# A change to a kernel

A Trainium2 kernel in raw Bass. Each change is traced through the code before it is run; then its result is given, and at the end why.

## The inputs

From the reference program:

~~~python
D_MODEL = 1024
BATCH = 1
SEQ = 256
DEPTH = 2
HEAD_DIM = 64
N_HEAD_SLOTS = D_MODEL // HEAD_DIM
MIX_WIDTH = N_HEAD_SLOTS * HEAD_DIM
HEADS_PER_MIXER = N_HEAD_SLOTS // 2
KV_HEADS = 2
GROUP = HEADS_PER_MIXER // KV_HEADS
HQ = HEADS_PER_MIXER * HEAD_DIM
KVW = KV_HEADS * HEAD_DIM
Q_BLOCK = 128
NSA_CMP_LEN = 32
NSA_CMP_STRIDE = 16
NSA_SEL_LEN = 64
NSA_SEL_TOP = 8
NSA_WINDOW = 512
NSA_FORCE = 1e4
SWA_WINDOW = 128
MOBA_BLOCK = 256
MOBA_TOP = 3
MOBA_Q_CHUNK = 32
REL_BUCKETS = 32
REL_MAX_DIST = 128
D_FF = ((8 * D_MODEL // 3 + 255) // 256) * 256
RMS_EPS = 1e-6
NEG = -1e30
AB_WIDTH = HQ + 6 * KVW + 3 * HEADS_PER_MIXER + HQ + 2 * KVW
CD_WIDTH = HQ + 2 * KVW + 3 * HQ
N_EVEN = (DEPTH + 1) // 2
N_ODD = DEPTH // 2
DEPTH_2 = 1
MIX_WIDTH_2 = D_MODEL
D_CONV = MIX_WIDTH_2 // 2
D_SSM = MIX_WIDTH_2 - D_CONV
CONV_HEAD_DIM = 64
CONV_HEADS = D_CONV // CONV_HEAD_DIM
CONV_WIDTH = 3
SSM_GROUP_CH = 16
SSM_GROUPS = D_SSM // SSM_GROUP_CH
SSM_STATE = 64
N_MOD = 9
def setup_inputs(seed=0):
    out = dict(first_inputs(seed))
    for name, value in second_inputs(seed + 1).items():
        if name != "x":
            out[name + "_2"] = value
    return out
def setup_inputs(seed=0):
    import zlib
    import numpy as np
    out = dict(_drawn_inputs(seed))
    spreads = {}
    factors = {'swa_sinks': 8.0,
     'b_mod_2': 3.171,
     'ffn1_norm_2': 8.0,
     'mix_norm_2': 3.829,
     'lambda_re_2': 64.0,
     'lambda_im_2': 29.6,
     'log_dt_2': 40.12,
     'ssm_b_re_2': 42.832,
     'ssm_b_im_2': 39.384,
     'ssm_c_re_2': 44.232,
     'ssm_c_im_2': 34.904,
     'glu_b_2': 56.613,
     'out_norm_conv_2': 35.513,
     'out_norm_ssm_2': 32.341,
     'ffn2_norm_2': 8.0}
    for name, (base, spread) in spreads.items():
        noise = np.random.default_rng([zlib.crc32(name.encode()), seed]).standard_normal(out[name].shape)
        drawn = base * np.exp(spread * noise) if base else spread * noise
        out[name] = __import__('jax').numpy.asarray(drawn.astype(out[name].dtype))
    for name, factor in factors.items():
        out[name] = (out[name] * factor).astype(out[name].dtype)
    return out
~~~

## The kernel

This version passes the check below. Parts that the changes do not touch are left out, as marked.

~~~python
import math
from contextlib import ExitStack
import numpy as np
import concourse.bass as bass
from concourse import mybir
NEG = -1e30
RAW, HL, AHEAD = 5, 6, 4
COLS, HALF = 2048, 1024
WORK0, NWORK = 4, 4
WIDE = ("f3",)
LNEXP = "natural_log_exp_and_others"
def small_items():
# ... lines 13 to 25 left out
def stream_plan():
    def mods(first, n):
        return [("mod", 2 * first + i) for i in range(2 * n)]
# ... lines 29 to 60 left out
    def up(self, *events, by=1):
        self.n += by
        for ev in events:
            self.value[ev] = self.n
        return self.sem, by
    def at(self, event):
        return self.sem, self.value.get(event, 1) if Tally.counting else self.value[event]
    def now(self):
        return self.sem, self.n
# ... lines 70 to 75 left out
    def wait_ge(self, sem, v):
        if v > self.met.get(id(sem), 0):
            self.met[id(sem)] = v
            self.e.wait_ge(sem, v)
class Banks:
# ... lines 81 to 84 left out
        self.idle, self.bank, self.before, self.holder = list(range(self.n)), {}, {}, {}
    def take(self, key):
        i = self.idle.pop(0)
        self.bank[key], self.before[key], self.holder[i] = i, self.holder.get(i), key
        return i
    def give(self, key):
        self.idle.append(self.bank[key])
class Walk:
# ... lines 93 to 114 left out
    def weight(self, key, half, ahead=AHEAD):
        j = self.where[key]
        n = self.at_unit[j, half]
        if self.plan[j][0] == "raw":
            return self.catch_up(n)
        return self.catch_up(n, self.place[min(self.order[j, half] + ahead, len(self.place) - 1)] - n)
# ... lines 121 to 129 left out
        for _ in range(n):
# ... lines 131 to 133 left out
    def mods(self, col, ahead=2):
        last = max(i for i, p in enumerate(self.plan) if p[0] == "mod" and 2 * p[1] < col)
        return self.catch_up(self.at_unit[last, 1], ahead)
def build(nc, xT, small, vecs, ssm, consts, firsts, WS, scratch, gates_out, out):
# ... lines 138 to 140 left out
    O = mybir.AluOpType
    F = mybir.ActivationFunctionType
# ... lines 143 to 151 left out
    with ctx:
        def sb(name, shape, dt=fp32):
            return ctx.enter_context(nc.sbuf_tensor(name, shape, dt))
        def tally(name):
            return Tally(nc, ctx, name)
        PS = ctx.enter_context(nc.psum_tensor("PS", [128, 8, 512], fp32))
# ... lines 158 to 162 left out
        X = sb("X", [128, 2, 1024])
        TMP = sb("TMP", [128, 8, 256])
        SQ = sb("SQ", [128, 8, 256])
        HB = sb("HB", [128, 2, 8, 256], f32r)
        HH, HLo = HB[:, 0], HB[:, 1]
# ... lines 168 to 171 left out
        MV = sb("MV", [128, 168])
        AV = sb("AV", [128, 8])
# ... lines 174 to 177 left out
        HDH = sb("HDH", [128, 3, 256], f32r)
        HDL = sb("HDL", [128, 3, 256], f32r)
        FB = sb("FB", [128, 1024])
        SC = sb("SC", [128, 13312])
        eps = sb("eps", [128, 2])
        NR = sb("NR", [128, 20])
        kint = sb("kint", [128, 16], i32)
        P, A, D, G = tally("pe_done"), tally("act_done"), tally("dve_done"), tally("pool_done")
# ... lines 186 to 192 left out
        banks = Banks(NWORK)
        HF, SIL = [FB[:, o:o + 512].rearrange("p (a n) -> p a n", a=2) for o in (0, 512)]
        def S(n):
            o, w = so[n]
            return SM[:, o:o + w]
        def C(n):
            o, w = co[n]
            return CN[:, o:o + w]
        def FI(n):
            return SC[:, 10752 + fo[n][0]:10752 + fo[n][0] + fo[n][1]]
        def bank(key):
            return PS[:, WORK0 + banks.bank[key], :]
        def acc_tile(n):
            return PS[:, n // 2, (n % 2) * 256:(n % 2) * 256 + 256]
        def acc_rows(qt):
# ... lines 208 to 219 stand in the diff
        def o_head(b, pr, half, q0):
            c = (pr % 2) * 256
            return PS[half * 64:half * 64 + 64, b + pr // 2, c + q0:c + 256]
# ... lines 223 to 239 left out
        sqf = flat(SQ[:, :, :])
# ... lines 241 to 251 left out
        gy = [flat(TMP[:, 4 * qt:4 * qt + 4, :]) for qt in range(2)]
        dg = RS[:, 2, :].rearrange("p (q n) -> p q n", q=2)
        v0_, v_, z_, q_, r_n = [NR[:, 2 * i:2 * i + 2] for i in range(5)]
        h_, x_ = NR[:, 12:16], NR[:, 16:20]
        first_halves = {t: [((t, "in", j) if t[0] == "f" else (t, j), h) for j in range(2) for h in range(2)]
# ... lines 257 to 315 left out
        def pe(e):
# ... lines 317 to 320 left out
            def mm(o, l, r, start, stop):
                return e.matmul(o, l, r, start=start, stop=stop, skip_group_check=True)
            def freed(key):
                return D.at(("free", key)) if ("free", key) in D.value else A.at(("free", key))
            def take(key):
                i = banks.take(key)
                last = banks.before[key]
                if last is not None and last[0] != "idle":
                    w.wait_ge(*freed(last))
                return PS[:, WORK0 + i, :]
            def busy_wide(n, src=HH):
                idle[0] += 1
                key = ("idle", idle[0])
                ps = take(key)
                for i in range(n):
                    mm(ps[:, :], src[:, 0, 0:128], flat(src[:, 0:2, :]), True, True)
                banks.give(key)
# ... lines 338 to 345 left out
            def mods(col):
                walk.mods(col)
            def weight(key, half):
                walk.weight(key, half)
                w.wait_ge(*D.at(("lo", order[where[key], half])))
                return split(key, half)
            def used(key, half):
                walk.done(key, half)
                return "unit", order[where[key], half]
# ... lines 355 to 360 left out
            def linear_fm(key, src, tag, kt, nt, prs=None):
                for pr in prs or range(nt // 2):
                    ps = take((key, pr))
                    for h in range(2):
                        half, t = (2 * pr + h) * 2 // nt, (2 * pr + h) % (nt // 2)
                        wt = [x.rearrange("p (t k n) -> p t k n", t=nt // 2, k=kt) for x in weight(key, half)]
# ... lines 367 to 381 left out
            def keys_values(key, between=()):
                ps = take((key, 0))
                wt = [x.rearrange("p (k n) -> p k n", k=8) for x in weight(key, 0)]
# ... lines 385 to 389 left out
                wt = [x.rearrange("p (k n) -> p k n", k=8) for x in weight(key, 1)]
                linear_tm(lambda qt: ps[:, 256 + qt * 128:384 + qt * 128], key, 1, range(8), wt, False, True)
                banks.give((key, 0))
            def values_only(key, between=()):
                ps = take((key, 0))
                for half in range(2):
                    for f, g in between if half else ():
                        f(g)
                    wt = [x.rearrange("p (k n) -> p k n", k=4) for x in weight(key, half)]
# ... lines 399 to 413 left out
            def linear_out(name, ks):
                for k in ks:
                    key = (name, k // 2)
                    wt = weight(key, k % 2)
# ... lines 418 to 425 left out
            def modulate(tag, sc, fill=(0, 0, 0, 0)):
                mods(sc + 8)
                if tag != "ab":
                    busy_wide(fill[0])
                    w.wait_ge(*D.at(("gy", tag, 3)))
# ... lines 431 to 440 left out
                for qt in range(2):
                    if qt and tag != "ab":
                        busy_wide(fill[2])
                    ps = take(("rb", tag, qt))
                    w.wait_ge(*D.at(("dg", tag, qt)))
                    mm(ps[:, 0:128], nones[:, :], dg[:, qt, :], True, True).then_inc(*P.up(("rb", tag, qt)))
# ... lines 447 to 470 stand in the diff
                               k == 7)
                            i = mm(pair[g][:, 0:256], wt[g][1][:, k, :], HH[:, k, :], False, k == 7)
                        else:
                            i = mm3(pair[g][:, g * 256:(g + 1) * 256], [x[:, k, :] for x in wt[g]], H2[k], k,
                                    g == 0 and k == 0, k == 7, tag)
                        if k == 7:
                            i.then_inc(*P.up(("in", tag, j, g), used(key, g)))
# ... lines 478 to 487 left out
                def last_down(j, qt, h, done):
                    w.wait_ge(*D.at(("hdl", tag, j)))
# ... lines 490 to 525 left out
            def values(tag, U_, p):
# ... lines 527 to 530 left out
                steps = [(n, kt) for n in range(0, nh, 2) for kt in range(nk)]
# ... lines 532 to 540 left out
            def out_half(name, ks, qt, gives=1, begins=0):
                def half_ready(k):
                    wt = weight((name, k // 2), k % 2)
# ... lines 544 to 549 left out
                for k in ks[:-2] if ends else ks:
                    wt = half_ready(k)
# ... lines 552 to 665 left out
            out_half("abo", (1, 2, 3), 0)
            out_half("abo", (4, 5), 0)
# ... lines 668 to 674 stand in the diff
            for i in range(6):
                linear_fm(("cd", i), H2, "cd", 8, 2)
# ... lines 677 to 732 left out
            values("cd", CD, 2)
            out_half("cdo", (4, 5), 1, 0, 4)
# ... lines 735 to 741 stand in the diff
                    ps = take(("turn", n, c))
                    w.wait_ge(*D.at(("bb", n)))
# ... lines 744 to 748 left out
            def lags(j):
                if j == 11:
                    ps = take("kk")
                    w.wait_ge(*D.at(("cl", 2)))
                    for i in range(16):
                        o = ps[32 * (i % 4):32 * (i % 4) + 32, i // 4 * 96:i // 4 * 96 + 96]
                        for c in range(2):
                            x = mm(o, BB[0][:, c, i, :], CL[:, c, i, 0:3, :], i < 4 and c == 0, c == 1)
# ... lines 757 to 763 stand in the diff
                for b in (0, 1):
                    take(("drive", b))
# ... lines 766 to 817 left out
            ps = take(("xs", "ssmy"))
            for k in (0, 2):
                total(ps, k, "ssmy", k == 0, k == 2)
# ... lines 821 to 827 stand in the diff
            walk = Walk(plan, units, where, order)
            def fn(o, a, f, **k):
                return e.activation(o, a, f, **k)
            def high(us):
                for j, h in us:
                    if plan[j][0] == "w":
                        s = order[j, h]
                        w.wait_ge(*loaded(j))
                        if s >= HL:
                            w.wait_ge(*P.at(("unit", s - HL)))
                        fn(HI[:, s % HL, :], raw_half(j, h), F.Copy).then_inc(*A.up(("hi", s)))
            def use(key, half, ahead=AHEAD):
                high(walk.weight(key, half, ahead))
                walk.done(key, half)
            def root(tag, slot):
                r, z = RS[:, slot, :], RS[:, 3, :]
                w.wait_ge(*P.at(("sum", tag)))
                fn(z, bank(("xs", tag))[:, 0:256], F.Ln, bias=eps[:, 0:1]).then_inc(*A.up())
                w.wait_ge(*A.now())
                fn(r, z, F.Exp, scale=-0.5).then_inc(*A.up(("rexp", tag)))
            def row_sums(tag, qt):
                w.wait_ge(*A.now())
                for h in range(2):
                    c = slice(h * 512, h * 512 + 512)
                    w.wait_ge(*(XIN.at("in") if tag == "ab" else D.at(("x", tag, qt, h))))
                    fn(junk(tag, qt)[:, c], X[:, qt, c], F.Square, scale=1.0 / 32,
                       accum_out=x_[:, 2 * qt + h:2 * qt + h + 1]).then_inc(*A.up(("s", tag, qt, h)))
            def first_root(tag, qt, parts_):
                w.wait_ge(*A.now())
                w.wait_ge(*D.at(("v0", tag, qt)))
                fn(z_[:, qt:qt + 1], parts_[:, 2 * qt + 1:2 * qt + 2], F.Ln, bias=v0_[:, qt:qt + 1]).then_inc(*A.up())
                w.wait_ge(*A.now())
                fn(r_n[:, qt:qt + 1], z_[:, qt:qt + 1], F.Exp, scale=-0.5).then_inc(*A.up(("rexp", tag, qt)))
            def spread(tag):
                for qt in range(2):
                    w.wait_ge(*P.at(("rb", tag, qt)))
                    fn(RS[:, 3, qt * 128:qt * 128 + 128], bank(("rb", tag, qt))[:, 0:128], F.Copy) \
                        .then_inc(*A.up(("free", ("rb", tag, qt))))
            def roots(tag):
                for qt in range(2):
                    row_sums(tag, qt)
                    first_root(tag, qt, x_)
            def modulate(tag, sh, sc):
                high(walk.mods(sc + 8))
                if tag != "ab":
                    next_weights(tag, 3)
                    spread(tag)
                for k in range(8):
                    w.wait_ge(*D.at(("tmp", tag, k)))
                    fn(HH[:, k, :], TMP[:, k, :], F.Identity, bias=MV[:, sh + k:sh + k + 1]) \
# ... lines 878 to 883 stand in the diff
                parts(tag, 2 * i, PS[:, i, :].rearrange("p (a b) -> p a b", a=2))
            def evacuate(key, dst, ev, scale=1.0):
                w.wait_ge(*P.at(("lin", key, 0)))
                fn(dst, bank((key, 0)), F.Copy, scale=scale).then_inc(*A.up(("free", (key, 0)), ev))
            def keys_values(key, dst, ev):
                ps = bank((key, 0))
                w.wait_ge(*P.at(("lin", key, 1)))
                fn(FMT[:, 12, :], ps[:, 0:256], F.Copy).then_inc(*A.up())
                fn(VT[:, :, dst:dst + 128], ps[:, 256:512].rearrange("p (q n) -> p q n", q=2), F.Copy) \
                    .then_inc(*A.up(("free", (key, 0)), ev))
            def values(key, dst, ev):
                w.wait_ge(*P.at(("lin", key, 1)))
                fn(VT[:, :, dst:dst + 256], bank((key, 0)).rearrange("p (q n) -> p q n", q=2), F.Copy) \
                    .then_inc(*A.up(("free", (key, 0)), ev))
# ... lines 898 to 901 left out
            def bank_square(tag, name, b):
                w.wait_ge(*P.at(("acc", name, b)))
                fn(junk(tag, b // 2)[:, b % 2 * 512:b % 2 * 512 + 512], PS[:, b, :], F.Square, scale=1.0 / 32,
                   accum_out=h_[:, b:b + 1]).then_inc(*A.up(("s", tag + "y", b // 2, b % 2)))
            def add_normed(tag, name, early):
# ... lines 907 to 919 left out
            def linear_out(name, ks, beyond=0):
                for i, k in enumerate(ks):
                    use((name, k // 2), k % 2, min(AHEAD, 7 - (i if len(ks) == 8 else k) + beyond))
            def next_weights(tag, n):
# ... lines 924 to 953 stand in the diff
                        fn(SIL[:, j % 2, :], bank((key, 0))[:, 0:256], F.Silu).then_inc(*A.up(("sil", tag, j)))
                    if j == 21:
                        e.preload_act_table_set(LNEXP)
                    w.wait_ge(*D.at(("hf", tag, j)))
                    if j > 2:
                        w.wait_ge(*P.at(("down", tag, j - 3)))
                    fn(HDH[:, j % 3, :], HF[:, j % 2, :], F.Copy).then_inc(*A.up(("hdh", tag, j)))
# ... lines 961 to 965 left out
            def moved(tag, i):
# ... lines 967 to 969 left out
                fn(p_slot(tag, i), bank(("t", tag, i)), F.Copy).then_inc(*A.up(("free", ("t", tag, i))))
# ... lines 971 to 1041 left out
                    exps("ab", i, *AB[i])
# ... lines 1043 to 1056 left out
            use(("abo", 0), 1)
            for i in (2, 3):
                w.wait_ge(*P.at(("v", "ab", 11 + 2 * i)))
# ... lines 1060 to 1067 stand in the diff
                    fn(s1, r_, F.Sin, scale=0.5).then_inc(*A.up("sin"))
                    fn(c1, r_, F.Abs).then_inc(*A.up("abs"))
                    w.wait_ge(*D.at("cosarg"))
# ... lines 1071 to 1078 left out
            def stick_scores(g):
# ... lines 1080 to 1083 left out
                fn(af, af, F.Exp, scale=-1.0).then_inc(*A.up())
                w.wait_ge(*A.now())
                fn(af, af, F.Ln, bias=1.0).then_inc(*A.up(("sl", g)))
# ... lines 1087 to 1128 left out
            out_parts("cdo", 0)
            out_parts("cdo", 1)
            w.wait_ge(*C2IN.at("cond"))
# ... lines 1132 to 1139 stand in the diff
                    w.wait_ge(*P.at(("turn", n, c)))
# ... lines 1141 to 1147 stand in the diff
                if j == 12:
                    w.wait_ge(*P.at("kk"))
                    w.wait_ge(*G.at("kt0"))
                    for b in range(4):
                        rows = slice(32 * b, 32 * b + 32)
# ... lines 1153 to 1160 stand in the diff
            for n in range(2):
                use(("in2", n), 0)
                use(("in2", n), 1)
                w.wait_ge(*P.at(("lin", ("in2", n), 0)))
                fn(U4[:, 2 * n:2 * n + 2].rearrange("p t j m -> p t m j"),
                   bank((("in2", n), 0)).rearrange("p (t m j) -> p t m j", t=2, j=4), F.Copy) \
                    .then_inc(*A.up(("free", (("in2", n), 0)), "u" if n else "u0"))
# ... lines 1168 to 1189 left out
            for pr in range(2):
                use(("glu", 0), pr)
                w.wait_ge(*P.at(("lin", ("glu", 0), pr)))
                for h in range(2):
                    j = 2 * pr + h
                    fn(Y[:, j, :], bank((("glu", 0), pr))[:, h * 256:(h + 1) * 256], F.Sigmoid,
                       bias=S("glub")[:, j:j + 1]).then_inc(*A.up(("sig", j), ("free", (("glu", 0), pr))))
# ... lines 1197 to 1200 left out
            for j in range(4):
                w.wait_ge(*D.at(("yn", j)))
                w.wait_ge(*P.at(("lin", ("glu", 0), 1)))
# ... lines 1204 to 1211 stand in the diff
            w = Waits(e)
            walk = Walk(plan, units, where, order)
# ... lines 1214 to 1223 left out
            def low(us):
                for j, h in us:
                    if plan[j][0] == "mod":
                        gemv(j, plan[j][1], h)
                    elif plan[j][0] == "w":
                        s = order[j, h]
                        w.wait_ge(*A.at(("hi", s)))
                        e.tensor_tensor(LO[:, s % HL, :], raw_half(j, h), HI[:, s % HL, :].bitcast(fp32),
                                        O.subtract).then_inc(*D.up(("lo", s)))
            def use(key, half, ahead=AHEAD):
                low(walk.weight(key, half, ahead))
                walk.done(key, half)
            def mods(col):
                low(walk.mods(col))
# ... lines 1238 to 1240 left out
                e.scalar_tensor_tensor(q, ps[:, 0:256], 1e-6, r, O.add, O.mult).then_inc(*D.up(("free", ("xs", tag))))
# ... lines 1242 to 1247 left out
            def mean(tag, qt, parts_, hs=(0, 1)):
                for h in hs:
                    w.wait_ge(*A.at(("s", tag, qt, h)))
                    p = parts_[:, 2 * qt + h:2 * qt + h + 1]
                    if h == 0:
                        e.tensor_scalar(v0_[:, qt:qt + 1], p, 1e-6, None, O.add).then_inc(*D.up(("v0", tag, qt)))
                    else:
                        w.wait_ge(*D.at(("v0", tag, qt)))
                        e.tensor_tensor(v_[:, qt:qt + 1], v0_[:, qt:qt + 1], p, O.add).then_inc(*D.up())
            def row_root(tag, qt):
                v, q, r = [x[:, qt:qt + 1] for x in (v_, q_, r_n)]
                w.wait_ge(*A.at(("rexp", tag, qt)))
                w.wait_ge(*D.now())
                e.tensor_scalar(q, v, r, r, O.mult, O.mult).then_inc(*D.up())
                w.wait_ge(*D.now())
                e.scalar_tensor_tensor(r, q, -3.0, r, O.add, O.mult).then_inc(*D.up())
                w.wait_ge(*D.now())
            def factors(tag, sc, gain, ahead=2):
                low(walk.mods(sc + 8, ahead))
                w.wait_ge(*D.now())
                e.scalar_tensor_tensor(AV[:, :], MV[:, sc:sc + 8], 1.0, gain, O.add, O.mult).then_inc(*D.up(("av", tag)))
# ... lines 1269 to 1271 left out
                e.tensor_scalar(dg[:, qt, :], C("ident"), r_n[:, qt:qt + 1], 0.5, O.mult, O.mult) \
                    .then_inc(*D.up(("dg", tag, qt)))
            def roots(tag):
                for qt in range(2):
                    mean(tag, qt, x_)
                    spread(tag, qt)
            def modulate(tag, sh):
                w.wait_ge(*D.now())
                def rest(k):
                    w.wait_ge(*A.at(("hh", tag, k)))
                    e.scalar_tensor_tensor(HLo[:, k, :], TMP[:, k, :], MV[:, sh + k:sh + k + 1],
                                           HH[:, k, :].bitcast(fp32), O.add, O.subtract).then_inc(*D.up(("hlo", tag, k)))
                for k in range(8):
                    w.wait_ge(*A.at(("free", ("rb", tag, 1))))
                    e.scalar_tensor_tensor(TMP[:, k, :], turned(k), AV[:, k:k + 1], RS[:, 3, :], O.mult, O.mult) \
                        .then_inc(*D.up(("tmp", tag, k)))
                    if tag == "ab" and k == 1:
                        low(walk.catch_up(walk.unit - 1, 1))
                    if k:
                        rest(k - 1)
# ... lines 1292 to 1297 stand in the diff
                    e.tensor_scalar(GV[:, :], MV[:, gcol:gcol + 8], f, None, O.mult).then_inc(*D.up(("gv", tag)))
                else:
                    e.scalar_tensor_tensor(GV[:, :], MV[:, gcol:gcol + 8], f, g, O.mult, O.mult) \
                        .then_inc(*D.up(("gv", tag)))
            def parts(tag, k, src, n=2):
                w.wait_ge(*A.at(("hh", tag, k)))
                e.tensor_tensor(HLo[:, k:k + n, :], src, HH[:, k:k + n, :].bitcast(fp32), O.subtract) \
                    .then_inc(*D.up(*[("hlo", tag, k + i) for i in range(n)]))
# ... lines 1306 to 1310 left out
            def gated_bank(tag, name, b, normed):
                w.wait_ge(*ROWIN.at(("grow", tag)))
                w.wait_ge(*P.at(("acc", name, b)))
                if normed:
                    w.wait_ge(*A.at(("s", tag + "y", b // 2, b % 2)))
                c = slice(b % 2 * 512, b % 2 * 512 + 512)
                e.tensor_tensor(gy[b // 2][:, c], PS[:, b, :], grow(tag)[:, c], O.mult).then_inc(*D.up(("gy", tag, b)))
            def new_rows(tag, qt):
                for h in range(2):
                    c = slice(h * 512, h * 512 + 512)
                    e.scalar_tensor_tensor(X[:, qt, c], gy[qt][:, c], r_n[:, qt:qt + 1], X[:, qt, c], O.mult, O.add) \
                        .then_inc(*D.up(("x", tag, qt, h)))
            def add_normed(tag, name, sc, gain, early):
# ... lines 1324 to 1336 left out
                mean(tag + "y", 1, h_, (1,))
                row_root(tag + "y", 1)
                new_rows(tag, 1)
# ... lines 1340 to 1345 stand in the diff
                        c = slice(h * 512, h * 512 + 512)
                        gated_bank(tag, name, 2 * qt + h, False)
                        w.wait_ge(*D.now())
# ... lines 1349 to 1356 stand in the diff
                    spread(tag, 1)
            def linear_out(name, ks, beyond=0):
                for i, k in enumerate(ks):
                    use((name, k // 2), k % 2, min(AHEAD, 7 - (i if len(ks) == 8 else k) + beyond))
            def next_weights(tag, n):
# ... lines 1362 to 1382 stand in the diff
                                .then_inc(*D.up(("free", (key, g)), ("sum", tag, j, g)))
                        w.wait_ge(*A.at(("sil", tag, j)))
                        w.wait_ge(*D.now())
                        e.tensor_tensor(HF[:, j % 2, :], HF[:, j % 2, :], SIL[:, j % 2, :], O.mult) \
                            .then_inc(*D.up(("hf", tag, j)))
                        w.wait_ge(*D.now())
                    else:
                        w.wait_ge(*A.at(("sil", tag, j)))
                        e.tensor_tensor(HF[:, j % 2, :], SIL[:, j % 2, :], bank((key, 0))[:, 256:512], O.mult) \
                            .then_inc(*D.up(("hf", tag, j), ("free", (key, 0))))
                    w.wait_ge(*A.at(("hdh", tag, j)))
                    e.tensor_tensor(HDL[:, j % 3, :], HF[:, j % 2, :], HDH[:, j % 3, :].bitcast(fp32), O.subtract) \
                        .then_inc(*D.up(("hdl", tag, j)))
# ... lines 1396 to 1512 left out
            low(walk.catch_up(walk.unit - 1, 1))
            use(("abo", 0), 0)
            use(("abo", 0), 1)
# ... lines 1516 to 1523 stand in the diff
                    e.tensor_scalar(o, a, x, None, f).then_inc(*D.up(*ev))
                else:
# ... lines 1526 to 1604 left out
                    e.tensor_tensor(zm[:, i, :], zm[:, i, :], bank(("sc", g, i))[:, 0:384], O.add) \
# ... lines 1606 to 1640 left out
            low(walk.spare(4))
            out_parts("cdo", 2)
            out_parts("cdo", 3)
# ... lines 1644 to 1651 stand in the diff
                yield tt(t1, x, qrb, O.mult)
                yield tt(t2, x, qib, O.mult)
                yield tt(o[:, 0], t1[:, 0], t2[:, 1], O.subtract if turn > 0 else O.add)
                yield tt(o[:, 1], t1[:, 1], t2[:, 0], O.add if turn > 0 else O.subtract, ev=ev)
            def inputs():
# ... lines 1657 to 1663 left out
                w.wait_ge(*G.at("turns"))
# ... lines 1665 to 1672 left out
            def outputs():
# ... lines 1674 to 1680 left out
                for u in range(4):
                    yield e.tensor_scalar(KT[:, u, 3, :], C("ident"), S("ssmd")[:, u:u + 1], None, O.mult) \
# ... lines 1683 to 1690 stand in the diff
            modulate("in2", 120)
            cv = S("conv").rearrange("p (k t) -> p k t", k=3)
            def scan(b4):
# ... lines 1694 to 1703 left out
                e.tensor_tensor(b[:, :, 1, :], ps[:, :, 1, :], t[:, :, 0, :], O.mult) \
                    .then_inc(*D.up(("free", ("drive", b4))))
                w.wait_ge(*D.now())
                e.tensor_tensor(v[:, 0], a[:, :, 0, :], a[:, :, 1, :], O.add).then_inc(*D.up())
                e.tensor_tensor(v[:, 1], b[:, :, 0, :], b[:, :, 1, :], O.subtract).then_inc(*D.up())
# ... lines 1709 to 1724 left out
                e.tensor_tensor(z, x, bank((key, 0)), O.mult).then_inc(*D.up(("free", (key, 0))))
# ... lines 1726 to 1772 left out
            for j in range(4):
                e.scalar_tensor_tensor(Y[:, j, :], Y[:, j, :], S("ons")[:, j:j + 1], r, O.mult, O.mult) \
# ... lines 1775 to 1783 stand in the diff
            for qt in range(2):
                mean("end", qt, x_)
                row_root("end", qt)
                e.tensor_scalar(r_n[:, qt:qt + 1], r_n[:, qt:qt + 1], -0.5, None, O.mult).then_inc(*D.up())
# ... lines 1788 to 1904 left out
        for engine in (pe, act, dve, pool, sp):
# ... lines 1906 to 1910 left out
        def _(e):
            pe(e)
        @block.scalar
        def _(e):
            act(e)
        @block.vector
        def _(e):
            dve(e)
        @block.gpsimd
        def _(e):
            pool(e)
        @block.sync
        def _(e):
# ... lines 1924 to 1951 left out
def kernel(**inputs):
# ... lines 1953 to 1958 left out
    def fm(w):
        k = w.shape[0] // 128
        return w.reshape(k, 128, -1).transpose(1, 0, 2).reshape(128, -1)
    def tiles(w):
        k = w.shape[0] // 128
        return w.reshape(k, 128, -1, 128).transpose(1, 2, 0, 3).reshape(128, -1)
# ... lines 1965 to 1969 left out
    ab = f["w_in_ab"][0]
    cd = f["w_in_cd"][0]
    abo, cdo = f["w_out_ab"][0], f["w_out_cd"][0]
    abo = np.concatenate([abo[pairs], abo[512 + pairs]])
    cdo = np.concatenate([cdo[pairs], cdo[512:]])
# ... lines 1975 to 1983 left out
    for j, (kind, key) in enumerate(plan):
# ... lines 1985 to 1988 left out
        elif key[0] in ("ab", "cd", "in2"):
            m, cs = {"ab": (ab, abc), "cd": (cd, cdc), "in2": (in2, i2c)}[key[0]]
            a = m[:, np.concatenate(cs)[key[1] * 256:key[1] * 256 + 256]]
            a = fm(a) if key in (("ab", 7), ("cd", 6), ("cd", 7)) else tiles(a)
        elif key[0] in ("abo", "cdo", "o2"):
            m = {"abo": abo, "cdo": cdo, "o2": f["w_out_2"][0]}[key[0]]
            a = fm(m[key[1] * 256:key[1] * 256 + 256])
        elif key[0] == "glu":
            a = tiles(f["glu_w_2"][0])
        elif key[0] == "cmp":
            s = np.stack([f["nsa_cmp_wk"][0], f["nsa_cmp_wv"][0]]).reshape(2, 16, 2, 64, 64)
# ... lines 2000 to 2007 stand in the diff
    def block_diag(a):
        o = np.zeros((16, 2, 64, 2, 16), f32)
# ... lines 2010 to 2051 left out
~~~

## The check

Each version is built for the chip and then run in the instruction-level simulator with its race detector on. The run must end, and the outputs must be finite and agree with the reference within bounds. A version can fail by a data race, a semaphore race, a deadlock, NaN or inf, wrong values, a read of memory that it has not written, or a refusal by the build. The simulator fills memory that was never written with NaN and refuses most reads of bytes that still belong to an earlier tile. The race detector takes semaphore waits and drains, with what follows from them, as order. Queue order serves between TensorE's matmuls and transposes, except in the row-tile case below; on another engine it does not order a compute instruction's write after an earlier compute instruction's read, whatever the distance. It also counts as data races, when nothing orders them, two engines on one PSUM bank and 32-partition quadrant, reads included; two matmuls from different row tiles of one tiling mode into one bank and quadrant; and two Pool instructions in which different Q7 cores both read or both write the same 16 partitions, the cores being counted from each operand's start partition. A wait on an engine's compute instruction covers its earlier compute instructions. Most reads of SBUF or PSUM bytes last written under another tensor's name are refused, padding included.

## Change 1, to the kernel above

~~~diff
--- before.py
+++ after.py
@@ -208,12 +208,18 @@
             return PS[:, 2 * qt:2 * qt + 2, :].rearrange("p b n -> p (b n)")
         def turned(k):
             return PS[:, k % 4, k // 4 * 256:k // 4 * 256 + 256]
+        def half_cols(qt):
+            return slice(qt * 128, qt * 128 + 128)
+        def turned_half(qt, k, n=1):
+            return PS[:, 2 * qt + k // 4, k % 4 * 128:(k % 4 + n) * 128]
+        def head_unit(tag, k):
+            return (tag, "in", k // 4), k // 2 % 2
         def grow(tag):
             if tag in ("f0", "f1", "f3"):
                 return FB[:, :]
             return SC[:, 7168:8192] if tag == "f2" else sqf[:, 0:1024]
         def junk(tag, qt):
-            return sqf[:, 1024:2048] if qt == 0 else sqf[:, 0:1024] if tag in ("ab", "f0", "f1", "f3") else FB[:, :]
+            return sqf[:, 1024:2048] if qt == 0 else sqf[:, 0:1024] if tag in ("ab", "f0", "f1", "f2", "f3") else FB[:, :]
         def o_ap(b, pr, half, qt):
             x = PS[half * 64:half * 64 + 64, b + pr // 2, :].rearrange("p (h n) -> p h n", h=2)
             return x[:, :, qt * 128:qt * 128 + 128]
@@ -447,24 +453,60 @@
                     banks.give(("rb", tag, qt))
                 if tag not in ("ab", "f0"):
                     busy_wide(fill[3], HDH)
+            def turn_half(tag, qt):
+                for h in range(2):
+                    w.wait_ge(*D.at(("xr", tag, qt, h)))
+                    for k in range(4 * h, 4 * h + 4):
+                        i = e.transpose(turned_half(qt, k), gy[qt][:, k * 128:k * 128 + 128], C("ident"))
+                    i.then_inc(*P.up(("turned", tag, qt, h)))
+            def head(tag, sc, fill):
+                mods(sc + 8)
+                busy_wide(fill[0])
+                turn_half(tag, 0)
+                busy_wide(fill[1], HDH)
+                for qt in range(2):
+                    ps = take(("head", tag, qt))
+                    for k in range(8):
+                        if qt == 0 and k == 6:
+                            turn_half(tag, 1)
+                        key, half = head_unit(tag, k)
+                        wt = [x[:, k % 2 * 512:k % 2 * 512 + 512] for x in weight(key, half)]
+                        a = [x[:, k, half_cols(qt)] for x in (HH, HLo)]
+                        w.wait_ge(*A.at(("hh", tag, qt, k)))
+                        mm(ps[:, :], a[0], wt[0], k == 0, False)
+                        mm(ps[:, :], a[0], wt[1], False, False)
+                        w.wait_ge(*D.at(("hlo", tag, qt, k)))
+                        i = mm(ps[:, :], a[1], wt[0], False, k == 7)
+                        if qt and k % 2:
+                            i.then_inc(*P.up(used(key, half), *([("head", tag, 1)] if k == 7 else [])))
+                    if not qt:
+                        i.then_inc(*P.up(("head", tag, 0)))
+                for qt in range(2):
+                    banks.give(("head", tag, qt))
+            def turn_hidden(tag):
+                ps = take(("hturn", tag))
+                for qt in range(2):
+                    w.wait_ge(*D.at(("hfh", tag, qt)))
+                    for n in range(2):
+                        i = e.transpose(ps[:, n * 256 + qt * 128:n * 256 + qt * 128 + 128],
+                                        HF[:, qt, n * 128:n * 128 + 128], C("ident"))
+                i.then_inc(*P.up(("hturn", tag)))
+                banks.give(("hturn", tag))
             def ffn(tag, slow, gcol):
                 def down(j):
                     key = (tag, "dn", j // 2)
                     wt = weight(key, j % 2)
                     w.wait_ge(*D.at(("hdl", tag, j)))
                     rows(tag, (HDH, HDL), j % 3, wt, j == 0, j == 21, [("down", tag, j), used(key, j % 2)])
-                for j in range(22):
+                for j in range(2, 22):
                     key = (tag, "in", j)
-                    wide = tag in WIDE and j > 0
+                    wide = tag in WIDE
                     pair = [take((key, g)) for g in range(2)] if wide else [take((key, 0))] * 2
                     wt = [[x.rearrange("p (k n) -> p k n", k=8) for x in weight(key, 0)]]
-                    if j == 0:
-                        wt.append([x.rearrange("p (k n) -> p k n", k=8) for x in weight(key, 1)])
-                        turns = [(g, k) for k in range(8) for g in range(2)]
-                    else:
-                        turns = [(g, k) for g in range(2) for k in range(8)]
-                    for g, k in turns:
+                    for g, k in [(g, k) for g in range(2) for k in range(8)]:
                         if len(wt) == g:
+                            if j == 2:
+                                turn_hidden(tag)
                             wt.append([x.rearrange("p (k n) -> p k n", k=8) for x in weight(key, 1)])
                         if wide:
                             mm(pair[g].rearrange("p (c n) -> p c n", c=2), wt[g][0][:, k, :], HB[:, :, k, :], k == 0,
@@ -668,7 +710,7 @@
             out_half("abo", (0, 1), 1)
             out_half("abo", (6, 7), 0)
             out_half("abo", range(2, 8), 1)
-            modulate("f0", 32, (6, 4, 5, 4))
+            head("f0", 32, (2, 0))
             ffn("f0", lambda j: None, 40)
             opened.clear()
             modulate("cd", 56, (6, 4, 5, 4))
@@ -735,7 +777,7 @@
             out_half("cdo", (4, 5), 0, 0, 4)
             out_half("cdo", (0, 1, 2, 3, 6, 7), 0, 1, 4)
             out_half("cdo", (0, 1, 2, 3, 6, 7), 1, 1, 4)
-            modulate("f1", 80, (6, 4, 5, 4))
+            head("f1", 80, (2, 2))
             def turn(j):
                 if j in (5, 6, 9, 10, 13, 14, 17, 18):
                     n, c = (j - 5) // 4, (j - 5) % 4
@@ -757,7 +799,7 @@
                     x.then_inc(*P.up("kk"))
                     banks.give("kk")
             ffn("f1", turn, 88)
-            modulate("f2", 104, (6, 4, 5, 4))
+            head("f2", 104, (10, 4))
             ffn("f2", lags, 112)
             modulate("in2", 128, (2, 2, 4, 4))
             def drive():
@@ -821,7 +863,7 @@
             banks.give(("xs", "ssmy"))
             out_half("o2", range(4, 8), 0)
             out_half("o2", range(4, 8), 1)
-            modulate("f3", 152, (2, 2, 4, 4))
+            head("f3", 152, (4, 4))
             ffn("f3", lambda j: None, 160)
         def act(e):
             w = Waits(e)
@@ -878,6 +920,44 @@
                         .then_inc(*A.up(("hh", tag, k)))
                 if tag != "ab":
                     next_weights(tag, 4)
+            def half_parts(tag, qt, sh):
+                w.wait_ge(*D.at(("av", tag)))
+                for k in range(8):
+                    w.wait_ge(*P.at(("turned", tag, qt, k // 4)))
+                    fn(HH[:, k, half_cols(qt)], turned_half(qt, k), F.Identity, bias=MV[:, sh + k:sh + k + 1],
+                       scale=AV[:, k:k + 1]).then_inc(*A.up(("hh", tag, qt, k), *([("hh", tag, k)] if qt else [])))
+            def add_halves(tag, name, sh, sc, normed, late):
+                w.wait_ge(*A.now())
+                def squares_of(*bs):
+                    for b in bs:
+                        if normed:
+                            bank_square(tag, name, b)
+                def output_root(qt):
+                    if normed:
+                        first_root(tag + "y", qt, h_)
+                squares_of(0, 1)
+                output_root(0)
+                if late:
+                    next_weights(tag, 1)
+                else:
+                    squares_of(2)
+                row_sums(tag, 0)
+                first_root(tag, 0, x_)
+                if late:
+                    next_weights(tag, 3)
+                else:
+                    squares_of(3)
+                    output_root(1)
+                half_parts(tag, 0, sh)
+                if late:
+                    next_weights(tag, 4)
+                    squares_of(2, 3)
+                    output_root(1)
+                row_sums(tag, 1)
+                first_root(tag, 1, x_)
+                e.preload_act_table_set("silu_and_others")
+                half_parts(tag, 1, sh)
+                next_weights(tag, 4)
             def parts(tag, k, src, n=2):
                 fn(HH[:, k:k + n, :], src, F.Copy).then_inc(*A.up(*[("hh", tag, k + i) for i in range(n)]))
             def out_parts(tag, i):
@@ -924,30 +1004,34 @@
                 for key, half in first_halves[tag][:n]:
                     high(walk.weight(key, half, 0))
             def ffn(tag, slow, gcol):
-                e.preload_act_table_set("silu_and_others")
-                for j in range(22):
+                for n, (key, half) in enumerate(first_halves[tag]):
+                    use(key, half)
+                    if n % 2:
+                        qt = n // 2
+                        w.wait_ge(*P.at(("head", tag, qt)))
+                        fn(SIL[:, qt, :], bank(("head", tag, qt))[:, 0:256], F.Silu).then_inc(*A.up(("silh", tag, qt)))
+                for j in range(2, 22):
                     key = (tag, "in", j)
                     high(walk.weight(key, 0))
-                    if j == 0:
-                        high(walk.weight(key, 1))
                     walk.done(key, 0)
-                    if j > 0:
-                        high(walk.weight(key, 1))
+                    high(walk.weight(key, 1))
                     walk.done(key, 1)
                     high(walk.catch_up(walk.unit - 1, 1))
                     if j == 12:
                         high(walk.mods(gcol + 8))
                     slow(j)
-                    if j > 1:
-                        w.wait_ge(*D.at(("hf", tag, j - 2)))
-                    if tag in WIDE and j > 0:
+                    if j == 2:
+                        w.wait_ge(*P.at(("hturn", tag)))
+                        fn(HDH[:, 0:2, :], bank(("hturn", tag)).rearrange("p (j n) -> p j n", j=2), F.Copy) \
+                            .then_inc(*A.up(("hdh", tag, 0), ("hdh", tag, 1)))
+                    w.wait_ge(*D.at(("hf", tag, j - 2) if j > 3 else ("hfh", tag, j - 2)))
+                    if tag in WIDE:
                         w.wait_ge(*P.at(("in", tag, j, 0)))
                         fn(SIL[:, j % 2, :], bank((key, 0))[:, 256:512], F.Copy).then_inc(*A.up(("part", tag, j, 0)))
                         w.wait_ge(*D.at(("sum", tag, j, 0)))
                         fn(SIL[:, j % 2, :], SIL[:, j % 2, :], F.Silu).then_inc(*A.up(("sil", tag, j)))
                         w.wait_ge(*P.at(("in", tag, j, 1)))
-                        if j > 1:
-                            w.wait_ge(*D.at(("hdl", tag, j - 2)))
+                        w.wait_ge(*D.at(("hdl", tag, j - 2)))
                         fn(HF[:, j % 2, :], bank((key, 1))[:, 256:512], F.Copy).then_inc(*A.up(("part", tag, j, 1)))
                     else:
                         w.wait_ge(*P.at(("in", tag, j, 1)))
@@ -1060,8 +1144,7 @@
                 out_parts("abo", i)
             e.preload_act_table_set(LNEXP)
             linear_out("abo", range(2, 8))
-            add_normed("f0", "abo", True)
-            modulate("f0", 24, 32)
+            add_halves("f0", "abo", 24, 32, True, True)
             def angles(j):
                 if j == 10:
                     w.wait_ge(*D.at("angle"))
@@ -1132,8 +1215,7 @@
             fn(CB[:, :], CB[:, :], F.Silu).then_inc(*A.up("cact"))
             e.preload_act_table_set(LNEXP)
             linear_out("cdo", (4, 5, 0, 1, 2, 3, 6, 7))
-            add_normed("f1", "cdo", True)
-            modulate("f1", 72, 80)
+            add_halves("f1", "cdo", 72, 80, True, True)
             def turn(j):
                 if j in (5, 6, 9, 10, 13, 14, 17, 18):
                     n, c = (j - 5) // 4, (j - 5) % 4
@@ -1141,7 +1223,7 @@
                     fn(BT[:, c, n].rearrange("p u s -> p (u s)"), bank(("turn", n, c)), F.Copy) \
                         .then_inc(*A.up(("free", ("turn", n, c)), "bt"))
             def lags(j):
-                if j == 0:
+                if j == 2:
                     w.wait_ge(*SSMIN.at("c"))
                     fn(CL[:, 0, :, 0, :], CRAW[:, 0], F.Copy).then_inc(*A.up())
                     fn(CL[:, 1, :, 0, :], CRAW[:, 1], F.Copy, scale=-1.0).then_inc(*A.up("c0"))
@@ -1153,8 +1235,7 @@
                         fn(KT[rows, :, 0:3, rows], bank("kk")[rows, 0:384].rearrange("p (u l n) -> p u l n", u=4, l=3),
                            F.Copy).then_inc(*A.up(("free", "kk"), "kk"))
             ffn("f1", turn, 88)
-            add_normed("f2", "f1", False)
-            modulate("f2", 96, 104)
+            add_halves("f2", "f1", 96, 104, True, False)
             ffn("f2", lags, 112)
             roots("in2")
             modulate("in2", 120, 128)
@@ -1204,8 +1285,7 @@
                 parts("o2", 4 + j, Y[:, j:j + 1, :], n=1)
             linear_out("o2", range(4, 8), 2)
             next_weights("f3", 3)
-            roots("f3")
-            modulate("f3", 144, 152)
+            add_halves("f3", "o2", 144, 152, False, False)
             ffn("f3", lambda j: None, 160)
             roots("end")
         def dve(e):
@@ -1292,6 +1372,25 @@
                 rest(7)
                 if tag != "ab":
                     next_weights(tag, 4)
+            def scaled_rows(tag, qt):
+                for h in range(2):
+                    c = slice(h * 512, h * 512 + 512)
+                    w.wait_ge(*D.at(("x", tag, qt, h)))
+                    e.tensor_scalar(gy[qt][:, c], X[:, qt, c], r_n[:, qt:qt + 1], -0.5, O.mult, O.mult) \
+                        .then_inc(*D.up(("xr", tag, qt, h)))
+            def half_parts(tag, qt, sh):
+                c, t3 = half_cols(qt), junk(tag, qt).rearrange("p (k n) -> p k n", k=8)
+                for k in range(8):
+                    w.wait_ge(*P.at(("turned", tag, qt, k // 4)))
+                    e.tensor_scalar(t3[:, k, :], turned_half(qt, k), AV[:, k:k + 1], MV[:, sh + k:sh + k + 1],
+                                    O.mult, O.add).then_inc(*D.up())
+                    if k in (1, 3, 7):
+                        n = {1: 0, 3: 2, 7: 4}[k]
+                        w.wait_ge(*A.at(("hh", tag, qt, k)))
+                        w.wait_ge(*D.now())
+                        e.tensor_tensor(HLo[:, n:k + 1, c], t3[:, n:k + 1, :], HH[:, n:k + 1, c].bitcast(fp32), O.subtract) \
+                            .then_inc(*D.up(*[("hlo", tag, qt, i) for i in range(n, k + 1)],
+                                            *([("hlo", tag, i) for i in range(n, k + 1)] if qt else [])))
             def gate(tag, gcol, f, g):
                 w.wait_ge(*D.now())
                 if g is None:
@@ -1340,6 +1439,45 @@
                 spread(tag, 0)
                 mean(tag, 1, x_)
                 spread(tag, 1)
+            def add_halves(tag, name, sh, sc, gain, normed, late):
+                def gated_rows(b):
+                    gated_bank(tag, name, b, normed)
+                    if normed:
+                        mean(tag + "y", b // 2, h_, (b % 2,))
+                def updated(qt):
+                    if normed:
+                        row_root(tag + "y", qt)
+                        new_rows(tag, qt)
+                    else:
+                        for h in range(2):
+                            c = slice(h * 512, h * 512 + 512)
+                            w.wait_ge(*D.at(("gy", tag, 2 * qt + h)))
+                            e.tensor_tensor(X[:, qt, c], X[:, qt, c], gy[qt][:, c], O.add).then_inc(*D.up(("x", tag, qt, h)))
+                def normed_rows(qt):
+                    mean(tag, qt, x_)
+                    row_root(tag, qt)
+                    scaled_rows(tag, qt)
+                factors(tag, sc, gain)
+                gated_rows(0)
+                gated_rows(1)
+                updated(0)
+                if late:
+                    next_weights(tag, 1)
+                else:
+                    gated_rows(2)
+                normed_rows(0)
+                if late:
+                    next_weights(tag, 2)
+                else:
+                    gated_rows(3)
+                half_parts(tag, 0, sh)
+                if late:
+                    next_weights(tag, 4)
+                    gated_rows(2)
+                    gated_rows(3)
+                updated(1)
+                normed_rows(1)
+                half_parts(tag, 1, sh)
             def add_gated(tag, name):
                 for qt in range(2):
                     for h in range(2):
@@ -1349,8 +1487,6 @@
                         e.tensor_tensor(X[:, qt, c], X[:, qt, c], gy[qt][:, c], O.add).then_inc(*D.up(("x", tag, qt, h)))
                         if (qt, h) == (1, 0) and tag != "end":
                             mean(tag, 0, x_)
-                    if tag == "f3" and qt == 0:
-                        next_weights(tag, 3)
                 if tag != "end":
                     spread(tag, 0)
                     mean(tag, 1, x_)
@@ -1362,21 +1498,30 @@
                 for key, half in first_halves[tag][:n]:
                     low(walk.weight(key, half, 0))
             def ffn(tag, later, steps, after, row):
-                for j in range(22):
+                for n, (key, half) in enumerate(first_halves[tag]):
+                    use(key, half)
+                    if n % 2:
+                        qt = n // 2
+                        w.wait_ge(*A.at(("silh", tag, qt)))
+                        e.tensor_tensor(HF[:, qt, :], SIL[:, qt, :], bank(("head", tag, qt))[:, 256:512], O.mult) \
+                            .then_inc(*D.up(("hfh", tag, qt), ("free", ("head", tag, qt))))
+                for j in range(2, 22):
                     key = (tag, "in", j)
                     low(walk.weight(key, 0))
-                    if j == 0:
-                        low(walk.weight(key, 1))
                     walk.done(key, 0)
-                    if j > 0:
-                        low(walk.weight(key, 1))
+                    low(walk.weight(key, 1))
                     walk.done(key, 1)
                     low(walk.catch_up(walk.unit - 1, 1))
                     if j == 12:
                         mods(row[0] + 8)
-                    for _ in range(steps):
+                    if j == 2:
+                        w.wait_ge(*A.at(("hdh", tag, 1)))
+                        e.tensor_tensor(HDL[:, 0:2, :], bank(("hturn", tag)).rearrange("p (j n) -> p j n", j=2),
+                                        HDH[:, 0:2, :].bitcast(fp32), O.subtract) \
+                            .then_inc(*D.up(("hdl", tag, 0), ("hdl", tag, 1), ("free", ("hturn", tag))))
+                    for _ in range(2 * steps if j < 4 else steps):
                         next(later, None)
-                    if tag in WIDE and j > 0:
+                    if tag in WIDE:
                         for g, o in enumerate((SIL[:, j % 2, :], HF[:, j % 2, :])):
                             w.wait_ge(*A.at(("part", tag, j, g)))
                             e.tensor_tensor(o, o, bank((key, g))[:, 0:256], O.add) \
@@ -1516,8 +1661,7 @@
             out_parts("abo", 2)
             out_parts("abo", 3)
             linear_out("abo", range(2, 8))
-            add_normed("f0", "abo", 32, S("nw")[:, 16:24], True)
-            modulate("f0", 24)
+            add_halves("f0", "abo", 24, 32, S("nw")[:, 16:24], True, True)
             def ts(o, a, x, y, f, g=None, ev=()):
                 w.wait_ge(*D.now())
                 if g is None:
@@ -1644,8 +1788,7 @@
             out_parts("cdo", 0)
             out_parts("cdo", 1)
             linear_out("cdo", (4, 5, 0, 1, 2, 3, 6, 7))
-            add_normed("f1", "cdo", 80, S("nw")[:, 48:56], True)
-            modulate("f1", 72)
+            add_halves("f1", "cdo", 72, 80, S("nw")[:, 48:56], True, True)
             def times(o, x, qr, qi, turn, ev):
                 t1, t2 = [states(tmpf[:, o:o + 1024]) for o in (0, 1024)]
                 qrb, qib = [q.unsqueeze(1).unsqueeze(3).to_broadcast([128, 2, 16, 32]) for q in (qr, qi)]
@@ -1683,8 +1826,8 @@
                         .then_inc(*D.up())
                 yield tt(KT[:, :, 0, :], KT[:, :, 0, :], KT[:, :, 3, :], O.add, ev=["kt"])
             ffn("f1", inputs(), 1, "f2", (88, -0.5, S("nw")[:, 56:64]))
-            add_normed("f2", "f1", 104, S("f1n"), False)
-            modulate("f2", 96)
+            next_weights("f2", 2)
+            add_halves("f2", "f1", 96, 104, S("f1n"), True, False)
             ffn("f2", outputs(), 1, "in2", (112, 0.5, None))
             factors("in2", 128, S("mxn"))
             add_gated("in2", "f2")
@@ -1775,9 +1918,8 @@
                     .then_inc(*D.up(("yn", j)))
                 parts("o2", 4 + j, Y[:, j:j + 1, :], n=1)
             linear_out("o2", range(4, 8), 2)
-            factors("f3", 152, S("f2n"))
-            add_gated("f3", "o2")
-            modulate("f3", 144)
+            next_weights("f3", 2)
+            add_halves("f3", "o2", 144, 152, S("f2n"), False, False)
             ffn("f3", iter(()), 0, "end", (160, 0.5, None))
             add_gated("end", "f3")
             w.wait_ge(*FIN.at("in"))
@@ -2000,8 +2142,11 @@
             a = s.transpose(2, 3, 0, 1, 4).reshape(128, 2048)
         elif key[1] == "in":
             g, u, _ = ff[key[0]]
-            c = slice(key[2] * 128, key[2] * 128 + 128)
-            a = tiles(np.concatenate([g[:, c], u[:, c]], 1))
+            if key[2] < 2:
+                a = fm(np.concatenate([g[:, 0:256], u[:, 0:256]], 1)[key[2] * 512:key[2] * 512 + 512])
+            else:
+                c = slice(key[2] * 128, key[2] * 128 + 128)
+                a = tiles(np.concatenate([g[:, c], u[:, c]], 1))
         else:
             a = fm(ff[key[0]][2][key[2] * 256:key[2] * 256 + 256])
         WS[j] = a
~~~

### Trace

1. Hunks in order.
- Helpers: `half_cols`, `turned_half` (banks 2qt and 2qt+1), `head_unit`; `junk("f2", 1)` moves from FB to `sqf[:, 0:1024]`.
- PE: `turn_half`, `head` (two work banks), `turn_hidden` (one work bank); `ffn` runs from j = 2; four `modulate` calls become `head`.
- ACT: `half_parts`, `add_halves`; `ffn` gets a Silu per row half and an HDH evacuation; `lags` fires at j = 2.
- DVE: `scaled_rows`, `half_parts`, `add_halves`; `ffn` gets HF and HDL from the head; `next_weights` is called with 2 before f2 and f3.
- Host: weight units 0 and 1 of each FFN input become `fm` blocks.

2. Host layout. For key[2] = 0 the rows are 0 to 511 of a 1024 x 512 matrix, and `fm` gives 4 blocks of 512 columns, 2048 in all. Half 0 holds k = 0, 1 and half 1 holds k = 2, 3. `head_unit` gives k = 0: (0, 0), k = 3: (0, 1), k = 4: (1, 0), k = 7: (1, 1), with `k % 2 * 512` inside the half. Output columns 0:256 are gate and 256:512 are up, for hidden tiles 0 and 1. ACT applies Silu to `[:, 0:256]` and DVE multiplies by `[:, 256:512]`. The numbers agree.

3. Does `turn_hidden` give the layout that `down` expects? HF[:, qt] holds 128 tokens by 256 hidden. Transposes for n = 0, 1 land at n*256 + qt*128, so tile n is hidden by 256 tokens, as HDH[:, n] needs. ACT copies on `("hturn", tag)`; DVE waits for `("hdh", tag, 1)` before it reads that bank. The two engines are in order on that bank. The head banks are likewise ordered: DVE waits for `("silh", tag, qt)`.

4. Reuse of the accumulator banks. PE writes banks 0 and 1 in `turn_half(tag, 0)` after `D.at(("xr", tag, 0, h))`. On DVE, xr follows `row_root`, which waits for `("rexp", tag, 0)`; the gated reads of banks 0 and 1 precede, `new_rows` reads their gy, and waits on `D.now()` cover them. ACT's `bank_square` of banks 0 and 1 precedes rexp. For f3 there are no squares. The overwrite is ordered, and for qt = 1 the same chain covers banks 2 and 3.

5. SBUF scratch: junk(tag, 0) is sqf 1024:2048. ACT's squares write it, then DVE's `t3`. DVE's first `t3` write waits for `("turned", tag, 0, 0)`, which rests on xr, on rexp, on the row sums. ACT's later squares for qt = 1 go to sqf 0:1024, a different half. `row_sums` starts with `A.now()`, so ACT's own rewrites are ordered. As for the f2 move, other users of sqf near there are in left-out lines, so nothing is concluded.
The TMP halves: gy rewriting starts after `factors`, which waits for `D.now()`, and `scaled_rows` follows `row_root`'s waits on `D.now()`. Those rewrites are ordered against DVE's own reads.

6. Who reads the transposed banks, and in what order? The old DVE `modulate` read `turned(k)` and wrote TMP; ACT read TMP after `("tmp", tag, k)`. Only DVE touched the PSUM bank there. Now ACT does
`w.wait_ge(*P.at(("turned", tag, qt, k // 4)))` and `fn(HH[:, k, half_cols(qt)], turned_half(qt, k), F.Identity, ...)`,
and DVE does
`w.wait_ge(*P.at(("turned", tag, qt, k // 4)))` and `e.tensor_scalar(t3[:, k, :], turned_half(qt, k), ...)`.
Both read PSUM directly.

7. Run for f0, qt = 0. `turned_half(0, 0)` is bank 0, columns 0:128, all 128 partitions. PE increments `("turned", "f0", 0, 0)` after the fourth transpose. ACT's k = 0 then waits only for av (long done) and turned. DVE's k = 0 waits only for turned; its first wait on ACT is `A.at(("hh", tag, qt, k))` at k = 1, after its reads of k = 0 and k = 1 have been issued. So DVE k = 0, 1 and ACT k = 0, 1 have no path between them.

8. Could an earlier wait close that? DVE's last wait on ACT before this is `("rexp", "f0", 0)` or one for weights in `next_weights`, all of them issued on ACT before its `half_parts(tag, 0, sh)`. ACT's last waits on DVE are v0, x and av; none follows DVE's t3 reads. At k = 2, 3 DVE waits only for hh 1 from earlier, while ACT goes on to k = 2 and 3 in the same bank 0. At k = 4 DVE moves to bank 1, with ACT's reads 4 to 7 unordered beside its own 4 to 7. For qt = 1 banks 2 and 3 repeat it. Nothing orders the pair.

9. Does the pair count, being two reads? The Trainium skill's page "PSUM — Partial Sum Buffer" states that ScalarE and VectorE reading one bank in one 32-partition quadrant at once raises `PSUM_COLLISION`, reads against reads included, whatever the columns. The check says the same of its detector. Elsewhere the two engines are kept apart on such a bank: `gated_bank` waits for `("s", ...)`, and `parts` for hh. Here the wait comes after the reads. This is a fault on every schedule as an unordered pair.

10. Weight supply, for a hang. In `head`, qt = 0 needs the lo parts of three halves (k = 0 to 5) before PE reaches `turn_half(tag, 1)` at k == 6. For late tags DVE calls `next_weights(tag, 4)` before it waits for turned qt = 1. For f3 it calls `next_weights("f3", 2)`, and `linear_out("o2", range(4, 8), 2)` ends with ahead = min(4, 7 - 7 + 2) = 2. If nothing else converts half 2, PE waits at k = 4 for its lo, and DVE waits in `half_parts(tag, 1, sh)` for turned 1: a cycle. `catch_up` and the plan are partly left out, so whether half 2 is already converted, for f2 or f3, stays undecided. It would in any case come after f0.

11. Operands of the new instructions: ACT Identity takes bias and scale as [128, 1] columns; DVE `tensor_scalar` takes two [128, 1] scalars of one dtype and one PSUM input; the HLo subtract has SBUF inputs starting at partition 0. `scaled_rows` uses a pointer and an immediate. All are legal. GpSimd gets no PSUM operand.

12. Weighing. The unordered ACT and DVE reads of bank 0 at f0's first half are certain and met first; the possible f3 wait cycle lies several stages later and rests on unseen lines. The forecast is a data race of the PSUM bank kind, at `half_parts` of f0, k = 0.

Verdict before the run: it fails with a data race (chance of passing: 5 in 100).

### Result

The version failed with a data race.

~~~text
PsumBankConflict: PSUM bank conflict (core 0): Activation READ(PS) and the earlier DVE READ(PS) both use PSUM bank 0, partitions 0-31, and nothing orders them: the earlier instruction is DVE instruction #326 and engine Activation is only synchronized with DVE instructions through #322.
Prior Instruction I-10137 : DVE TensorScalarPtr out=[dt.float32@SQ_set+1152:[[2048, 128], [1, 128]]] in=[dt.float32@PS_set+128:[[4096, 128], [1, 128]], dt.float32@AV_set+1:[[8, 128], [1, 1]], dt.float32@MV_set+25:[[168, 128], [1, 1]]] op0=AluOpType.mult reverse0=False op1=AluOpType.add reverse1=False apply_transpose=False is_tensor_scalar_addr=False is_scalar_tensor_tensor=False is_tensor_tensor_scan=False negate_second_output=False  update:S[dve_done]++1
Current Instruction I-8208 : ACT Activation wait:S[pe_done]>=103 out=[dt.float32r@HB_set:[[4096, 128], [1, 128]]] in=[dt.float32@PS_set:[[4096, 128], [1, 128]], dt.float32@MV_set+24:[[168, 128], [1, 1]], dt.float32@AV_set:[[8, 128], [1, 1]], 0] func=ActivationFunctionType.Identity  update:S[act_done]++1
~~~

## Trying a fix

Step 7 found this fault. DVE #326, the k = 1 read at `PS_set+128`, and Activation's k = 0 read share bank 0; Activation knows DVE only through #322. A repair can order both readers for each bank; waiting in DVE's `half_parts` covers every tag and row half.

~~~diff
--- before.py
+++ after.py
@@ -1383,4 +1383,5 @@
                 for k in range(8):
                     w.wait_ge(*P.at(("turned", tag, qt, k // 4)))
+                    w.wait_ge(*A.at(("hh", tag, qt, k // 4 * 4 + 3)))
                     e.tensor_scalar(t3[:, k, :], turned_half(qt, k), AV[:, k:k + 1], MV[:, sh + k:sh + k + 1],
                                     O.mult, O.add).then_inc(*D.up())
~~~

DVE enters a bank only after ACT's fourth read of it, while ACT goes on in the other bank. ACT's four reads need only `turned` of that bank and no new DVE event, so the wait closes no cycle. The main risk is the one of step 10: for f2 or f3, PE may want the third weight half while DVE waits for the second `turned`. That rests on left-out lines and keeps the chance moderate. Chance of passing: 62 in 100.

The patched version deadlocked.

~~~text
DeadlockException: Deadlock detected!
simulate(): machine quiescent with 17 timeline(s) still parked — deadlock:
  core 0 I-12018: parked on SemWait { wait: SyncWait { sync_type: semaphore, id: 100, ant_name: Some("pe_done"), wait_mode: sem_ge_imm, wait_value: Some(451), wait_reg: None }, receive_overhead_ns: 11 }
  core 0 I-12607: parked on SemWait { wait: SyncWait { sync_type: semaphore, id: 102, ant_name: Some("dve_done"), wait_mode: sem_ge_imm, wait_value: Some(1349), wait_reg: None }, receive_overhead_ns: 8 }
  core 0 I-13058: parked on SemWait { wait: SyncWait { sync_type: semaphore, id: 102, ant_name: Some("dve_done"), wait_mode: sem_ge_imm, wait_value: Some(1256), wait_reg: None }, receive_overhead_ns: 0 }
[cut]
~~~

### A second try, on top of the first

The run shows that the bank race is gone and a deadlock that it hid now shows, the cycle left open in step 10. The excerpt is cut after three of 17 timelines and names no engine. I-12018, likely DVE, waits for `pe_done` 451; I-13058 wants `dve_done` 1256 and I-12607 wants 1349, so DVE has stopped short of 1256. Likely f3: `next_weights("f3", 2)` covers halves 0 and 1, and without `late` nothing converts more before `half_parts(tag, 1, sh)`. DVE waits there for `turned`, but PE turns the second rows at k == 6, after needing half 2's `lo` at k = 4. A repair can supply half 2 between the row halves. ACT's `add_halves` has the same gap for f2, so both get it.

~~~diff
--- before.py
+++ after.py
@@ -954,4 +954,6 @@
                     squares_of(2, 3)
                     output_root(1)
+                else:
+                    next_weights(tag, 3)
                 row_sums(tag, 1)
                 first_root(tag, 1, x_)
@@ -1477,4 +1479,6 @@
                     gated_rows(2)
                     gated_rows(3)
+                else:
+                    next_weights(tag, 3)
                 updated(1)
                 normed_rows(1)
~~~

DVE supplies the third `lo` before it waits for the second `turned`, so PE passes k = 4 and 5 and turns the rows. The `hi` slot needs only units that PE finished before `head`. Where a half is already converted, the call should add nothing. The risks are a different cycle in the cut part of the message and a fault in f3's wide tiles or the tail that the hang hid. Chance of passing: 72 in 100.

The patched version passed the check.

The pass confirms the first patch's bank order and that supplying more weights ends the deadlock; the patched version was not run on a chip. It cures both faults. The f3 reading, I-12018 as DVE, and ACT's gap "for f2" were guesses that the cut message and the left-out lines do not settle. The two `next_weights(tag, 3)` hunks were not tested apart; for f3, ACT already called `next_weights("f3", 3)`.

## Why change 1 failed

The deciding rule is in the message and in the Trainium skill's page on PSUM: two engines on one bank and quadrant collide, reads included. Before the change DVE alone read the transposed banks, and ACT took TMP from SBUF. A chip would be harmed if the reads overlapped: by that page the run ends with status 1004 and colliding readers mostly get wrong data (not run).

The second fault's rule: an engine must not wait for an event that lies, in another engine's program order, behind work that needs something which the first engine supplies only after that wait. The printed lines of the old PE `modulate` call no `weight` (lines 431 to 440 are left out), and DVE's `add_gated` called `next_weights(tag, 3)` for f3. The change put three weight halves ahead of the second transposes in `head` and removed that call.

The trace in hindsight. The forecast was right, and by the right cause. Steps 6 to 8 decided it, and step 7's unordered set, k = 0 and 1 on each engine, contains the reported pair. Step 10's possible wait cycle was well placed: with the race gone a deadlock showed, and more `next_weights` calls between the row halves ended it, though which of f2 and f3 hung rests on left-out lines. Step 5 left other users of sqf open; the patched version's pass shows no fault there under the check.

To carry over. When a change lets a second engine access a PSUM bank in the same 32-partition quadrant, look for waits, direct or through a third engine, that put one engine's access before the other's, even if both only read and their columns differ. When a change puts work that needs another engine's output ahead of an event, check that the supplier does not wait for that event first.
